# A change to a kernel

A Trainium2 kernel in raw Bass. Each change is traced through the code before it is run; then its result is given, and at the end why.

## The inputs

From the reference program:

~~~python
D_MODEL = 1024
BATCH = 1
SEQ = 512
DEPTH = 2
CHUNK = 64
QBLOCK = 128
HEAD_DIM = 64
EPS = 1e-6
H_FOX = 8
H_CHK = 8
N_LEFT_CHUNKS = 8
BAND = (N_LEFT_CHUNKS + 1) * CHUNK
REL_CLIP = 256
N_REL = CHUNK - 1 + REL_CLIP + 1
FORGET_BIAS = 3.0
H_SB = 8
H_MLA = 8
Q_LORA = 384
KV_LORA = 256
NOPE_DIM = 64
ROPE_DIM = 32
V_DIM = 64
ROPE_THETA = 10000.0
D_FF = 4 * D_MODEL
N_EVEN = (DEPTH + 1) // 2
N_ODD = DEPTH // 2
W_FOX = H_FOX * HEAD_DIM
W_CHK = H_CHK * HEAD_DIM
W_SB = H_SB * HEAD_DIM
W_MLA = H_MLA * V_DIM
SPLIT_AB = [W_FOX, W_FOX, W_FOX, H_FOX, W_CHK, W_CHK, W_CHK]
SPLIT_CD = [W_SB, W_SB, W_SB, Q_LORA, KV_LORA, ROPE_DIM]
IN_AB = sum(SPLIT_AB)
IN_CD = sum(SPLIT_CD)
MIX_AB = W_FOX + W_CHK
MIX_CD = W_SB + W_MLA
DEPTH_2 = 1
NORM_EPS = 1e-6
NEG_INF = -1e30
FORCE_SCORE = 1e9
DIFF_HEADS = 4
DIFF_VDIM = 2 * HEAD_DIM
DIFF_Q_BLOCK = 128
NSA_HEADS = 8
NSA_KV_GROUPS = 2
NSA_HPG = NSA_HEADS // NSA_KV_GROUPS
CMP_LEN = 32
CMP_STRIDE = 16
SEL_LEN = 64
WINDOW = 512
def setup_inputs(seed=0):
    out = dict(first_inputs(seed))
    for name, value in second_inputs(seed + 1).items():
        if name != "x":
            out[name + "_2"] = value
    return out
def setup_inputs(seed=0):
    import zlib
    import numpy as np
    out = dict(_drawn_inputs(seed))
    spreads = {}
    factors = {'rel_bias': 2.786,
     'q_norm': 8.0,
     'kv_norm': 5.384,
     'attn_norm_g_2': 4.949,
     'diff_subln_g_2': 7.46,
     'cmp_pe_k_2': 8.0,
     'cmp_pe_v_2': 3.51,
     'ffn_norm_g_2': 4.114,
     'final_norm_g_2': 2.808}
    for name, (base, spread) in spreads.items():
        noise = np.random.default_rng([zlib.crc32(name.encode()), seed]).standard_normal(out[name].shape)
        drawn = base * np.exp(spread * noise) if base else spread * noise
        out[name] = jnp.asarray(drawn.astype(out[name].dtype))
    for name, factor in factors.items():
        out[name] = (out[name] * factor).astype(out[name].dtype)
    return out
~~~

## The kernel

This version passes the check below. Parts that the changes do not touch are left out, as marked.

~~~python
from contextlib import ExitStack, contextmanager
import numpy as np
import concourse.bass as bass
from concourse import mybir
F32 = mybir.dt.float32
F32R = mybir.dt.float32r
I32 = mybir.dt.int32
ALU = mybir.AluOpType
ACT = mybir.ActivationFunctionType
X = mybir.AxisListType.X
P = 128
S = 512
# ... lines 13 to 95 left out
        for name, by in per.items():
# ... lines 97 to 162 left out
E_ROPE = {}
for h in sorted(E_PLAN):
    for name, p, turn in ends_of(h):
        if name in ROTATED:
            E_ROPE[name, p] = len(E_ROPE) + 1
# ... lines 168 to 178 left out
def build(nc, slabs, x_in, params_in, consts_in, pos1_in, pos2_in, rel_in, lam_in, y_out):
    n_slabs = slabs.shape[0]
    rel_rows = nc.dram_tensor("rel_rows", (8, E_LEN), F32, kind="Internal").ap()
    with ExitStack() as stack:
        def sb(name, shape, dt=F32, scope=stack):
            return scope.enter_context(nc.sbuf_tensor(name, [P] + list(shape), dt))
        def sem(name):
            return stack.enter_context(nc.semaphore(name))
# ... lines 187 to 197 left out
        region = ExitStack()
        q_t, k_t = sb("q_t", [2, S], F32, region), sb("k_t", [2, S], F32, region)
        region.close()
        region = ExitStack()
        QT, KTT = sb("QT", [2, S], F32, region), sb("KT", [2, S], F32, region)
        QM, KM = sb("QM", [2, S], F32, region), sb("KM", [2, S], F32, region)
        region.close()
        hold = stack.enter_context(nc.sbuf_tensor("region_qk", [P, 8 * S], F32))
        del hold
        V, VT = sb("V", [2, NB, P]), sb("VT", [S])
        probs, turned = sb("probs", [2, 2, S]), sb("turned", [2, S])
        tmp = sb("tmp", [4, S])
        small = sb("small", [32])
        top, mass, share = sb("top", [2, 2]), sb("mass", [2, 2]), sb("share", [2, 2])
        wf = sb("wf", [KT, 40], F32R)
        tops, cmp_w, sub_g = sb("tops", [NB, 2]), sb("cmp_w", [NB, 2]), sb("sub_g", [1])
        neg_lam = sb("neg_lam", [1])
        rstd, rstd_in = sb("rstd", [S]), sb("rstd_in", [S])
        gain2 = sb("gain2", [KT])
        region = ExitStack()
        fox = sb("fox", [S], F32R, region)
        fox_of = sb("fox_of", [4, P], F32R, region)
        table, causal_ab = sb("table", [2, 2, S], F32, region), sb("causal_ab", [S], F32, region)
        lam_parts = sb("lam_parts", [S], F32, region)
        region.close()
        region = ExitStack()
        cn_hi, cn_lo = sb("cn_hi", [C_TILES, S], F32R, region), sb("cn_lo", [C_TILES, S], F32R, region)
        kr = sb("kr", [S], F32, region)
        inner = ExitStack()
        c_raw = sb("c_raw", [C_TILES, S], F32, inner)
        inner.close()
        region.close()
        region = ExitStack()
        k_sel, k_win = sb("k_sel", [S], F32, region), sb("k_win", [S], F32, region)
        V_sel, V_win = sb("V_sel", [NB, P], F32, region), sb("V_win", [NB, P], F32, region)
        kcmp, V_cmp = sb("kcmp", [CQ], F32, region), sb("V_cmp", [P], F32, region)
        o_raw = sb("o_raw", [S], F32, region)
        gates = sb("gates", [NB, 24], F32, region)
        sc_c, pc = sb("sc_c", [NB, CQ], F32, region), sb("pc", [NB, CQ], F32, region)
        blk = sb("blk", [CMP_M, CC], F32, region)
        blk_hi, blk_lo = sb("blk_hi", [CMP_M, CC], F32R, region), sb("blk_lo", [CMP_M, CC], F32R, region)
        left = ExitStack()
        x2 = sb("x2", [2, S], F32, left)
        left.close()
        left = ExitStack()
        hs, hx, hidT = sb("hs", [256], F32, left), sb("hx", [2, CC], F32, left), sb("hidT", [2, CC], F32, left)
        left.close()
        region.close()
        region = ExitStack()
        m_first = sb("m_first", [KT, S], F32, region)
        g_b = sb("g_b", [KT, S], F32, region)
        del m_first
        region.close()
        region = ExitStack()
        m_hi, m_lo = sb("m_hi", [KT, S], F32R, region), sb("m_lo", [KT, S], F32R, region)
        region.close()
        hold = stack.enter_context(nc.sbuf_tensor("region_m", [P, 2 * KT * S + 4], F32))
        del hold
        region = ExitStack()
        sq, acc, acc2 = sb("sq", [2, S], F32, region), sb("acc", [S], F32, region), sb("acc2", [S], F32, region)
        region.close()
        region = ExitStack()
        soft = sb("soft", [2, 2, S], F32, region)
        region.close()
        region = ExitStack()
        sq_e, rs = sb("sq_e", [S], F32, region), sb("rs", [S], F32, region)
        pcT = sb("pcT", [2, S], F32, region)
        region.close()
        hold = stack.enter_context(nc.sbuf_tensor("region_n", [P, 4 * S], F32))
        del hold
        ident, ones = consts[:, CO["ident"]], consts[:, CO["ones"]]
        x_landed = [sem(f"x_landed{j}") for j in range(KT)]
        small_landed, pos_landed, params_landed = sem("small_landed"), sem("pos_landed"), sem("params_landed")
        forget_split, forget_full, forget_in = sem("forget_split"), sem("forget_full"), sem("forget_in")
        neg_b_ready, fox_hi, eps_ready = sem("neg_b_ready"), sem("fox_hi"), sem("eps_ready")
        zeros_ready = sem("zeros_ready")
        rel_landed, rel_stored, t_landed = sem("rel_landed"), sem("rel_stored"), sem("t_landed")
        raw_landed = [sem("raw_landed0"), sem("raw_landed1")]
        slab_hi, slab_split = sem("slab_hi"), sem("slab_split")
        gemm_full, gemm_free = sem("gemm_full"), sem("gemm_free")
# ... lines 278 to 284 stand in the diff
        gained_out, y_ready = sem("gained_out"), sem("y_ready")
        angles_ready, sines_ready = sem("angles_ready"), sem("sines_ready")
        gates_soft, lam_in_ready, lam_exp = sem("gates_soft"), sem("lam_sums"), sem("lam_exp")
        h32_ready, w1_used, kr_ready = sem("h32_ready"), sem("w1_used"), sem("kr_ready")
        x2_ready, blk_ready, blk_hi_ready = sem("x2_ready"), sem("blk_ready"), sem("blk_hi_ready")
        logits_ready, pc_exp, pc_ready = sem("logits_ready"), sem("pc_exp"), sem("pc_ready")
        slab_used = sem("slab_used")
        halved, blk_lo_ready = sem("halved"), sem("blk_lo_ready")
        hid_exp, hid_ready, gate_exp = sem("hid_exp"), sem("hid_ready"), sem("gate_exp")
        sub_sq, sub_rstd, sub_scaled = sem("sub_sq"), sem("sub_rstd"), sem("sub_scaled")
        out_copied = sem("out_copied")
        scored, maxed, weighed = sem("scored"), sem("maxed"), sem("weighed")
        shared, evened, flipped = sem("shared"), sem("evened"), sem("flipped")
        taken, valued = sem("taken"), sem("valued")
        norm_full, mean_ready, gate_ready = sem("norm_full"), sem("mean_ready"), sem("gate_ready")
        block = stack.enter_context(nc.Block())
        marks = {}
        @block.sync
        def _(sp):
            sp.dma_start(raw[:, 0, :], slabs[0]).then_inc(raw_landed[0], 16)
            for j in (0, 2, 4, 6):
                sp.dma_start(x[:, j, :], x_in[j * P:(j + 1) * P, :]).then_inc(x_landed[j], 16)
            sp.dma_start(consts[:, :], consts_in).then_inc(small_landed, 16)
            sp.dma_start(raw[:, 1, :], slabs[1]).then_inc(raw_landed[1], 16)
            sp.dma_start(lam_parts[:, 0:256], lam_in.partition_broadcast(P)).then_inc(pos_landed, 16)
            sp.dma_start(turned[0:8, 1, 0:N_REL], rel_in).then_inc(rel_landed, 16)
            for cosine, pos_in in ((cos1, pos1_in), (cos2, pos2_in)):
                sp.dma_start(cosine[:, :].bitcast(I32), pos_in.partition_broadcast(P)).then_inc(pos_landed, 16)
            with sp.Fori(1, n_slabs // 2) as i:
                for j in range(2):
                    sp.wait_ge(slab_split, i * 4 + (2 * j - 2))
                    sp.dma_start(raw[:, j, :], slabs[i * 2 + j]).then_inc(raw_landed[j], 16)
            if n_slabs % 2:
                sp.wait_ge(slab_split, 2 * (n_slabs - 2))
                sp.dma_start(raw[:, 0, :], slabs[n_slabs - 1]).then_inc(raw_landed[0], 16)
            for n in range(0, len(FINAL), 2):
                sp.wait_ge(y_ready, n + 1)
                sp.dma_start(y_rows(y_out, n), x[:, slice(*FINAL[n]), :]).then_inc(y_stored, 16)
            sp.wait_ge(y_stored, 16 * len(FINAL))
        @block.gpsimd
        def _(pool):
            with pool.Fori(0, n_slabs // 2) as i:
                for j in range(2):
                    for k in range(2):
                        part = slice(k * (SLAB // 2), (k + 1) * (SLAB // 2))
                        pool.wait_ge(slab_hi, i * 4 + (2 * j + k + 1))
                        pool.tensor_tensor(w_lo[:, j, part], raw[:, j, part], w_hi[:, j, part].bitcast(F32),
                                           ALU.subtract).then_inc(slab_split, 1)
            if n_slabs % 2:
                for k in range(2):
                    part = slice(k * (SLAB // 2), (k + 1) * (SLAB // 2))
                    pool.wait_ge(slab_hi, 2 * n_slabs + k - 1)
                    pool.tensor_tensor(w_lo[:, 0, part], raw[:, 0, part], w_hi[:, 0, part].bitcast(F32),
                                       ALU.subtract).then_inc(slab_split, 1)
        @block.tensor
        def _(pe):
            c = Counts()
            def open_bank():
                if c.gemm.past(1):
                    pe.wait_ge(gemm_free, c.gemm.at(-1))
                return G[:, c.gemm.slot, :]
            def product(out, kt, width, rhs_hi, rhs_lo, first, last, col=None):
                col = kt * P if col is None else col
                w = slice(col, col + width)
                high, low = w_hi[:, c.slab.slot, w], w_lo[:, c.slab.slot, w]
                pe.matmul(out, high, rhs_hi, start=first, stop=False)
                pe.matmul(out, high, rhs_lo, start=False, stop=False)
                return pe.matmul(out, low, rhs_hi, start=False, stop=last)
            def gemm_slab(hi, lo, tiles=KT, width=P, fresh=0, ready=None):
                bank = open_bank()
                for kt in range(tiles):
                    if kt % 4 == 0:
                        pe.wait_ge(slab_split, c.slab.at(1 + kt // 4, 2))
                    if fresh:
                        pe.wait_ge(act_lo, c.lo.at(kt + 1))
                    last = product(bank[0:width, :], kt, width, hi[:, kt, :], lo[:, kt, :],
                                   kt == 0, kt == tiles - 1)
                last.then_inc(gemm_full, 1)
                c.slab.now += 1
                c.gemm.now += 1
# ... lines 365 to 694 left out
            def e_turn(name, p):
# ... lines 696 to 724 left out
                elif name == "cs":
                    pe.wait_ge(rope_ready, E_ROPE["nq", p])
# ... lines 727 to 741 left out
            def e_scores(s):
# ... lines 743 to 745 left out
                if br == 0:
                    keys, need = KTT[:, p % 2, :], max(E_ROPE["q", p], E_ROPE["k", p])
                else:
                    keys = (k_sel, k_win)[br - 1][:, :]
                    need = max(E_ROPE["nq", p], E_ROPE[("ks", "kw")[br - 1], 0])
                if i == 0:
                    pe.wait_ge(rope_ready, need)
# ... lines 753 to 848 left out
        def _(act):
            c = Counts()
            def split(off=2):
# ... lines 852 to 856 left out
                for k in range(2):
                    part = slice(k * (SLAB // 2), (k + 1) * (SLAB // 2))
                    act.activation(w_hi[:, m % 2, part], raw[:, m % 2, part], ACT.Copy).then_inc(slab_hi, 1)
# ... lines 860 to 885 left out
            def gained(j, gains):
                act.activation(h_hi[:, j, :], x[:, j, :], ACT.Copy, scale=gains[:, j:j + 1]).then_inc(act_hi, 1)
# ... lines 888 to 890 left out
            def round_norm(hi, tiles):
                for j in range(tiles):
                    act.wait_ge(h32_ready, c.h32.at(1))
                    act.activation(hi[:, j, :], tmp[:, j % 2, :], ACT.Copy).then_inc(act_hi, 1)
# ... lines 895 to 939 left out
            def even(s, w, need):
                b = s % 2
                act.wait_ge(shared, need)
                for head in range(2):
                    act.activation(probs[:, b, head, 0:w], probs[:, b, head, 0:w], ACT.Copy,
                                   scale=share[:, b, head:head + 1]).then_inc(evened, 1)
            def mixed(p):
                act.wait_ge(valued, 8 * (p + 1))
                act.activation(u_hi[:, p, :], OB[:, :], ACT.Copy).then_inc(act_hi, 1)
# ... lines 949 to 969 left out
            act.activation(fox[64:72, :], tmp[0:8, 2, :], ACT.Copy).then_inc(fox_hi, 1)
            act.wait_ge(fox_ready, 7)
            act.activation(fox[96:104, :], fox[32:40, :].bitcast(F32), ACT.Copy).then_inc(fox_hi, 1)
# ... lines 973 to 1013 left out
            def mlp(gains, more=None, beside=lambda j: None):
                def up(first):
                    for j in range(8):
# ... lines 1017 to 1020 left out
                        act.activation(u_hi[:, j, :], tmp[:, 2 + (c.gemm.now - 1) % 2, :],
                                       ACT.Copy).then_inc(act_hi, 1)
# ... lines 1023 to 1078 left out
                    act.activation(c_raw[:, 0:2, 0:w], z, ACT.Relu)
                    act.activation(part, part, ACT.Ln, bias=ones[:, 0:1]).then_inc(softened, 1)
            def cd_mixed(p):
                act.wait_ge(valued, 64 + 8 * (p + 1))
                act.activation(u_hi[:, p, :], OB[:, :], ACT.Copy).then_inc(act_hi, 1)
            marks["latent_act"] = marks["slabs_used"] = 0
            cd_products(0, 8)
            rsqrt(rstd_in)
            round_norm(cn_hi, Q_TILES)
            cd_products(8, 16)
            rsqrt(rstd_in)
            round_norm(cn_hi[:, Q_TILES:, :], KV_TILES)
            cd_products(16, CD_AHEAD)
            for s in range(CD_STEPS + 1):
                if s % 4 == 1 and s >= 5:
                    cd_mixed((s - 5) // 4)
                if s <= STICK_STEPS:
                    soften(s)
                if STICK_STEPS <= s < CD_STEPS:
                    weigh(AB_STEPS + s, (s % 4 + 1) * P)
                cd_products(*cd_half(s, 0))
                if STICK_STEPS <= s < CD_STEPS:
                    even(s, (s % 4 + 1) * P, AB_STEPS + s - STICK_STEPS + 1)
                cd_products(*cd_half(s, 1))
            cd_mixed(7)
            c.hi.now += KT
            project_out(gains_of("mlp1"))
            mlp(gain2, gains_of("final1"))
            gemm_slab()
            act.wait_ge(norm_full, c.norm.at(1))
            c.norm.now += 1
            link(act.activation(rstd_in[:, :], OB[:, :], ACT.Ln, bias=small[:, 5:6], scale=1.0 / D))
            act.activation(tmp[:, 2, :], rstd_in[:, :], ACT.Exp, scale=-1.0).then_inc(squared_rstd, 1)
            act.activation(rstd_in[:, :], rstd_in[:, :], ACT.Exp, scale=-0.5).then_inc(rstd_ready, 1)
            c.rstd.now += 1
            act.wait_ge(mean_ready, c.mean.at(1))
            c.mean.now += 1
            c.norm.now += 1
            link(act.activation(rstd[:, :], rstd[:, :], ACT.Ln, bias=small[:, 5:6], scale=1.0 / D))
            act.activation(rstd[:, :], rstd[:, :], ACT.Exp, scale=-0.5).then_inc(rstd_ready, 1)
            c.rstd.now += 1
            def windows(src, kv):
                for g in range(2):
                    rows = slice(64 * g, 64 * g + 64)
                    act.activation(x2[0:64, g, :], src[rows, :], ACT.Copy).then_inc(x2_ready, 1)
                    act.activation(x2[64:128, g, 0:S - 1], src[rows, 1:S], ACT.Copy).then_inc(x2_ready, 1)
            def blocks_high(kv):
                act.wait_ge(blk_ready, kv + 1)
                act.activation(blk_hi[:, :, :], blk[:, :, :], ACT.Copy).then_inc(blk_hi_ready, 1)
            def e_late(name, p):
                if name == "kc":
                    act.wait_ge(rope_ready, E_ROPE["kc", 0])
                    windows(sq_e[:, :], 0)
                elif name == "vc":
                    act.wait_ge(blk_ready, 1)
                    windows(VT[:, :], 1)
                elif name == "ns":
                    act.wait_ge(sub_scaled, p + 1)
                    act.activation(u_hi[:, p, :], sq_e[:, :], ACT.Copy).then_inc(act_hi, 1)
            def e_end(name, p):
                if name == "tk":
                    act.wait_ge(gemm_free, c.gemm.at())
                    act.activation(hidT[:, :, :], hx[:, :, :], ACT.Exp, scale=-1.0).then_inc(hid_exp, 1)
                elif name == "gt":
                    act.wait_ge(gemm_free, c.gemm.at())
                    act.activation(gates[:, :, :], gates[:, :, :], ACT.Exp, scale=-1.0).then_inc(gate_exp, 1)
                elif name == "cs":
                    act.wait_ge(logits_ready, p + 1)
                    act.activation(pc[:, :, :], sc_c[:, :, :], ACT.Exp).then_inc(pc_exp, 1)
                elif name == "ns":
                    act.wait_ge(gemm_free, c.gemm.at())
                    link(act.activation(rs[:, :], rs[:, :], ACT.Ln))
                    act.activation(rs[:, :], rs[:, :], ACT.Exp, scale=-0.5).then_inc(sub_rstd, 1)
            taken_out = {}
            def e_swaps(h):
                for name, p, turn in ends_of(h):
                    if name in ROTATED:
                        n = E_ROPE[name, p]
                        act.wait_ge(gemm_free, taken_out[name, p])
                        if n > 2:
# ... lines 1159 to 1166 stand in the diff
                        blocks_high(0)
                for name, p, turn in ends_of(h - 1):
                    e_late(name, p)
                for name, p, j, n in E_PLAN.get(h, ()):
                    if name == "w1" and j % 4 == 3 and j < n - 1:
                        act.wait_ge(w1_used, 3 * p + j // 4 + 1)
                        split()
                        c.slab.now += 1
                    if j == n - 1:
                        if n == 1:
                            c.gemm.now += 1
                        elif name != "q" or p > 0:
                            gemm_slab()
                        taken_out[name, p] = c.gemm.at()
                        e_end(name, p)
                if h == 11:
                    blocks_high(1)
            def e_square(p):
                act.wait_ge(valued, e_valued(4 * (p + 1)))
                if p >= 1:
                    act.wait_ge(act_lo, marks["e_lo"] + p)
                act.activation(sq_e[:, :], OB[:, :], ACT.Square).then_inc(sub_sq, 1)
                act.activation(o_raw[:, :], OB[:, :], ACT.Copy).then_inc(out_copied, 1)
            def e_halve(s):
                b, w = s % 2, e_step(s)[3]
                act.wait_ge(shared, 48 + s + 1)
                act.activation(probs[:, b, 1, 0:w], probs[:, b, 1, 0:w], ACT.Copy, scale=share[:, b, 1:2]).then_inc(halved, 1)
            def e_mixed(p):
                act.wait_ge(valued, e_valued(DIFF_STEPS + 8 * (p + 1)))
                act.activation(u_hi[:, 4 + p, :], OB[:, :], ACT.Copy).then_inc(act_hi, 1)
            for h in range(-E_AHEAD, 0):
                e_half(h)
                e_swaps(h)
            for s in range(E_STEPS + 1):
                if s % 4 == 1 and 5 <= s <= DIFF_STEPS + 1:
                    e_square((s - 5) // 4)
                if s % 8 == 1 and s > DIFF_STEPS + 8:
                    e_mixed((s - DIFF_STEPS - 9) // 8)
                if s < E_STEPS:
                    weigh(E_BASE + s, e_step(s)[3])
                if s > 0:
                    e_swaps(2 * s - 1)
                e_half(2 * s)
                if s < DIFF_STEPS:
                    e_halve(s)
                elif s < E_STEPS:
                    even(s, e_step(s)[3], 48 + s + 1)
                e_swaps(2 * s)
                e_half(2 * s + 1)
            e_mixed(3)
            c.hi.now += KT
            act.preload_act_table(ACT.Sigmoid)
            for n in range(KT):
                act.activation(g_b[:, n, :], g_b[:, n, :], ACT.Sigmoid).then_inc(gate_ready, 1)
                gemm_slab()
                act.wait_ge(gemm_free, c.gemm.at())
                act.activation(tmp[:, n % 2, :], tmp[:, n % 2, :], ACT.Sigmoid).then_inc(gate_ready, 1)
                c.gate.now += 2
                c.gemm.now += 2
                slab_done()
            act.preload_act_table_set("natural_log_exp_and_others")
            project_out(gains_of("ffn2"))
            def swiglu(tiles, first=False, finish=False):
                for j in range(tiles):
                    gemm_slab()
                    if first and j == 0:
                        rsqrt(rstd)
                        act.preload_act_table(ACT.Silu)
                    act.wait_ge(gemm_free, c.gemm.at())
                    act.activation(tmp[:, j % 2, :], tmp[:, j % 2, :], ACT.Silu).then_inc(gate_ready, 1)
                    c.gate.now += 1
                    gemm_slab()
                    act.wait_ge(h32_ready, c.h32.at(1))
                    c.h32.now += 1
                    act.activation(u_hi[:, j, :], tmp[:, 2 + j % 2, :], ACT.Copy).then_inc(act_hi, 1)
                    c.hi.now += 1
                if finish:
                    act.preload_act_table_set("natural_log_exp_and_others")
                for j in range(KT):
                    if c.slab.now + 2 >= n_slabs:
# ... lines 1247 to 1250 left out
                    if finish:
                        act.wait_ge(gemm_free, c.gemm.at())
                        square(x[:, j, :])
                        act.activation(g_b[:, j, :], x[:, j, :], ACT.Copy,
# ... lines 1255 to 1268 left out
        def _(dve):
# ... lines 1270 to 1605 left out
                dve.wait_ge(act_hi, c.hi.at(p + 1))
                dve.tensor_tensor(u_lo[:, p, :], OB[:, :], u_hi[:, p, :].bitcast(F32),
                                  ALU.subtract).then_inc(act_lo, 1)
            def shared_keys(par):
                dve.wait_ge(scored, 64 + 2 * (12 + 4 * par))
                dve.tensor_copy(KTT[64:96, par, :], kr[0:32, :])
                dve.tensor_copy(KM[64:96, par, :], kr[0:32, :]).then_inc(kr_ready, 1)
            cd_evacuated(0, 8)
            mean(P * Q_TILES, rstd_in)
            norm_tiles(c_raw, "q_norm", cn_hi, cn_lo, Q_TILES)
            cd_evacuated(8, 16)
            mean(P * KV_TILES, rstd_in, 0)
            norm_tiles(c_raw[:, Q_TILES:, :], "kv_norm", cn_hi[:, Q_TILES:, :], cn_lo[:, Q_TILES:, :], KV_TILES)
            wide_mask(c_raw[:, 2, :], "chunk")
            cd_evacuated(16, CD_AHEAD)
            for s in range(CD_STEPS + 1):
                if STICK_STEPS <= s < CD_STEPS:
                    maxima(AB_STEPS + s, (s % 4 + 1) * P, [c_raw[:, 2, S - (s % 4 + 1) * P:S]] * 2)
                if s % 4 == 1 and s > STICK_STEPS:
                    cd_mixed((s - 5) // 4)
                if s <= STICK_STEPS:
                    cd_evacuated(*cd_half(s, 0))
                if s % 4 == 1 and 5 <= s < STICK_STEPS:
                    cd_mixed((s - 5) // 4)
                if s >= 1:
                    cd_take(s - 1)
                if s > STICK_STEPS:
                    cd_evacuated(*cd_half(s, 0))
                if s < STICK_STEPS:
                    stick(s)
                elif s < CD_STEPS:
                    cd_shares(s)
                cd_evacuated(*cd_half(s, 1))
                if s in (11, 15):
                    shared_keys((s - 11) // 4)
            cd_mixed(7)
            c.hi.now += KT
            c.lo.now += KT
            c.gemm.settle(cd_after)
            add_out(gains_of("mlp1"))
            def second_block(j):
                if j == 1:
                    wide_mask(sin1, "causal")
                if j == 3:
                    dve.memset(kcmp[:, :], 0.0)
                    link(dve.memset(V_cmp[:, :], 0.0))
            mlp(gain2, more=True, beside=second_block)
            dve.wait_ge(norm_full, c.norm.at(2))
            dve.wait_ge(squared_rstd, 1)
            dve.tensor_tensor(rstd[:, :], SC[:, 3, :], tmp[:, 2, :], ALU.mult).then_inc(mean_ready, 1)
            c.norm.now += 2
            dve.wait_ge(rstd_ready, c.rstd.at(2))
            c.rstd.now += 2
            link(dve.tensor_tensor(rstd[:, :], rstd[:, :], rstd_in[:, :], ALU.mult))
            for table2 in (cos2, sin2):
                link(dve.tensor_tensor(table2[:, :], table2[:, :], rstd[:, :], ALU.mult))
            link(dve.tensor_scalar(sub_g[:, :], params[:, PC["subln"]], 1.0 - LAM_INIT, None, ALU.mult))
            e_hi, e_lo = c.hi.now, c.lo.now
            window = bass.AP(x2[:, :, :].tensor, 0, [x2[:, :, :].ap[0], [2, CMP_M], [S, 2],
                                                     [CMP_STRIDE, CMP_BLOCKS]])
            def e_blocks(kv):
                dve.wait_ge(x2_ready, 4 * (kv + 1))
                dve.tensor_tensor(
                    blk[:, :, :].rearrange("p m (g c) -> p m g c", g=2), window,
                    params[:, PC[("pe_k", "pe_v")[kv]]].unsqueeze(2).unsqueeze(3).to_broadcast([P, CMP_M, 2, CMP_BLOCKS]),
                    ALU.add).then_inc(blk_ready, 1)
            def e_blocks_low(kv):
                dve.wait_ge(blk_hi_ready, kv + 1)
                dve.tensor_tensor(blk_lo[:, :, :], blk[:, :, :], blk_hi[:, :, :].bitcast(F32),
                                  ALU.subtract).then_inc(blk_lo_ready, 1)
            def e_third(name, p):
                if name == "kc":
                    e_blocks(0)
                elif name == "ns":
                    dve.wait_ge(act_hi, c.hi.at(p + 1))
                    dve.tensor_tensor(u_lo[:, p, :], sq_e[:, :], u_hi[:, p, :].bitcast(F32),
                                      ALU.subtract).then_inc(act_lo, 1)
            def rotated(name, p):
                return {"q": QT[:, p % 2, :], "nq": QT[:, p % 2, :], "k": KTT[:, p % 2, :], "ks": k_sel[:, :],
                        "kw": k_win[:, :], "kc": sq_e[:, :]}[name]
# ... lines 1686 to 1692 stand in the diff
                    dve.wait_ge(hid_exp, p + 1)
                    link(dve.tensor_scalar(hidT[:, :, :], hidT[:, :, :], 1.0, None, ALU.add))
                    link(dve.reciprocal(hidT[:, :, :], hidT[:, :, :]))
                    dve.tensor_tensor(hidT[:, :, :], hidT[:, :, :], hx[:, :, :], ALU.mult).then_inc(hid_ready, 1)
                elif name == "gt":
                    dve.wait_ge(gate_exp, 1)
                    link(dve.tensor_scalar(gates[:, :, :], gates[:, :, :], 1.0, None, ALU.add))
                    link(dve.reciprocal(gates[:, :, :], gates[:, :, :]))
                elif name == "cs":
                    p4 = pc[:, :, :].rearrange("p i (h c) -> p i h c", h=2)
                    keep = consts[:, CO["cmp_keep"]].rearrange("p (i c) -> p i c", i=NB)
                    dve.wait_ge(pc_exp, p + 1)
                    link(dve.tensor_reduce(tops[:, :, :], p4, X, ALU.add))
                    link(dve.reciprocal(cmp_w[:, :, :], tops[:, :, :]))
                    dve.tensor_tensor(cmp_w[:, :, :], cmp_w[:, :, :], gates[:, :, p:p + 5:4], ALU.mult)
                    link(dve.tensor_tensor(p4, p4, keep.unsqueeze(2).to_broadcast([P, NB, 2, 32]), ALU.mult))
                    dve.tensor_tensor(p4, p4, cmp_w[:, :, :].unsqueeze(3).to_broadcast([P, NB, 2, 32]),
                                      ALU.mult).then_inc(pc_ready, 1)
                elif name == "ns":
                    dve.wait_ge(sub_rstd, p + 1)
                    dve.scalar_tensor_tensor(sq_e[:, :], o_raw[:, :], sub_g[:, :], rs[:, :], ALU.mult,
                                             ALU.mult).then_inc(sub_scaled, 1)
            e_banks, e_after = ring((e for h in sorted(E_PLAN) for e in E_PLAN[h]), c.gemm.slot)
            def e_first(name, p, turn):
                bank = G[:, e_banks[name, p], :]
                if name == "v" and p == 1:
                    dve.wait_ge(x2_ready, 8)
                if name == "vt" and p >= 2:
                    dve.wait_ge(valued, e_valued(4 * (p - 1)))
# ... lines 1722 to 1728 stand in the diff
                    scale = QK_SCALE if name in ("q", "nq") else 1.0
                    dve.scalar_tensor_tensor(tmp[:, E_ROPE[name, p] % 2, :], bank, -scale, sin2[:, :], ALU.mult, ALU.mult)
                    last = dve.scalar_tensor_tensor(rotated(name, p), bank, scale, cos2[:, :], ALU.mult, ALU.mult)
                elif name in ("v", "vc", "vs", "vw"):
                    last = dve.tensor_tensor(VT[:, :], bank, rstd[:, :], ALU.mult)
                elif name == "ng":
                    last = dve.tensor_tensor(VT[0:24, :], bank[0:24, :], rstd[0:24, :], ALU.mult)
                elif name == "b":
                    last = dve.tensor_tensor(g_b[:, p, :], bank, rstd[:, :], ALU.mult)
                elif name == "w1":
                    last = dve.tensor_copy(hs[0:CC, :], bank[0:CC, 0:256])
                elif name in ("vt", "vst", "vwt"):
                    last = dve.tensor_copy({"vt": V[:, p % 2, :, :], "vst": V_sel[:, :, :], "vwt": V_win[:, :, :]}[name],
                                           bank)
                elif name == "gt":
                    last = dve.tensor_copy(gates[:, :, :], bank[:, 0:NB * 24])
                elif name == "tk":
                    last = dve.tensor_copy(hx[:, :, :], bank[:, 0:2 * CC])
                elif name == "w2" and p == 0:
                    dve.tensor_copy(kcmp[0:64, 0:CMP_BLOCKS], bank[0:64, 0:CMP_BLOCKS])
                    last = dve.tensor_copy(kcmp[64:128, 32:32 + CMP_BLOCKS], bank[0:64, CMP_BLOCKS:CC])
                elif name == "w2":
                    dve.tensor_copy(V_cmp[0:CMP_BLOCKS, 0:HEAD], bank[0:CMP_BLOCKS, 0:HEAD])
                    last = dve.tensor_copy(V_cmp[32:32 + CMP_BLOCKS, HEAD:P], bank[0:CMP_BLOCKS, HEAD:P])
                elif name == "ns":
                    last = dve.tensor_scalar(rs[:, :], bank, 1.0 / P, EPS, ALU.mult, ALU.add)
                elif name == "cs":
                    neg = consts[:, CO["cmp_neg"]].rearrange("p (i c) -> p i c", i=NB)
                    last = dve.tensor_tensor(sc_c[:, :, :].rearrange("p i (h c) -> p i h c", h=2),
                                             bank[:, 0:NB * CQ].rearrange("p (i h c) -> p i h c", i=NB, h=2),
                                             neg.unsqueeze(2).to_broadcast([P, NB, 2, 32]), ALU.add)
                elif name == "pct":
                    last = dve.tensor_copy(pcT[0:CQ, p % 2, :], bank[0:CQ, :])
                last.then_inc(gemm_free, 1)
                dve.wait_ge(gemm_free, c.gemm.at())
                if name == "cs":
                    s4 = sc_c[:, :, :].rearrange("p i (h c) -> p i h c", h=2)
                    link(dve.tensor_reduce(tops[:, :, :], s4, X, ALU.max))
                    dve.tensor_tensor(s4, s4, tops[:, :, :].unsqueeze(3).to_broadcast([P, NB, 2, 32]),
                                      ALU.subtract).then_inc(logits_ready, 1)
            def e_half(h):
                for name, p, turn in ends_of(h - 3):
                    if name == "kc":
                        e_blocks_low(0)
                for name, p, turn in ends_of(h - 2):
                    e_third(name, p)
                for name, p, turn in ends_of(h - 1):
                    if name not in ROTATED:
                        e_second(name, p)
                for name, p, turn in ends_of(h):
                    e_first(name, p, turn)
                if h == 4:
                    e_blocks(1)
                    link(dve.memset(pcT[64:128, :, :], 0.0))
                if h == 12:
                    e_blocks_low(1)
            def e_take(s):
                p, i, br, w = e_step(s)
                b = s % 2
                dve.wait_ge(flipped, E_BASE + s + 1)
                if s >= 1:
                    dve.wait_ge(valued, e_valued(s))
                if br == 0:
                    last = dve.tensor_copy(turned[:, 0, 0:w], SC[:, 2 * b, 0:w])
                else:
                    last = dve.tensor_copy(turned[:, :, 0:w], SC[:, 2 * b:2 * b + 2, 0:w])
                last.then_inc(taken, 1)
            def e_shares(s):
                p, i, br, w = e_step(s)
                b = s % 2
                dve.wait_ge(weighed, 96 + 2 * (s + 1))
                link(dve.reciprocal(share[:, b, :], mass[:, b, :]))
                if br == 0:
                    last = dve.tensor_scalar(share[:, b, 1:2], share[:, b, 1:2], neg_lam[:, :], None, ALU.mult)
                else:
                    at = 8 * br + p
                    last = dve.tensor_tensor(share[:, b, :], share[:, b, :], gates[:, i, at:at + 5:4], ALU.mult)
                last.then_inc(shared, 1)
            def e_combine(s):
                b, w = s % 2, e_step(s)[3]
# ... lines 1809 to 2010 left out
~~~

## The check

Each version is built for the chip and then run in the instruction-level simulator with its race detector on. The run must end, and the outputs must be finite and agree with the reference within bounds. A version can fail by a data race, a semaphore race, a deadlock, NaN or inf, wrong values, a read of memory that it has not written, or a refusal by the build. The simulator fills memory that was never written with NaN and refuses most reads of bytes that still belong to an earlier tile.

## Change 1, to the kernel above

~~~diff
--- before.py
+++ after.py
@@ -278,7 +278,7 @@
         act_hi, act_lo = sem("act_hi"), sem("act_lo")
         sq_ready, acc_ready, softened = sem("sq_ready"), sem("acc_ready"), sem("softened")
         rstd_ready, squared_rstd = sem("rstd_ready"), sem("squared_rstd")
-        swapped, rope_ready = sem("swapped"), sem("rope_ready")
+        swapped, rope_ready = [sem("swapped0"), sem("swapped1")], sem("rope_ready")
         dve_step, act_step = sem("dve_step"), sem("act_step")
         rel_ready, masks_ready, fox_ready = sem("rel_ready"), sem("masks_ready"), sem("fox_ready")
         t_ready, y_stored = sem("t_ready"), sem("y_stored")
@@ -1159,8 +1159,7 @@
                             act.wait_ge(rope_ready, n - 2)
                         for r in range(0, P, 32):
                             o = r ^ 32
-                            last = act.activation(tmp[r:r + 32, 2 + n % 2, :], tmp[o:o + 32, n % 2, :], ACT.Copy)
-                        last.then_inc(swapped, 1)
+                            act.dma_start(tmp[r:r + 32, 2 + n % 2, :], tmp[o:o + 32, n % 2, :]).then_inc(swapped[n % 2], 16)
             def e_half(h):
                 for name, p, turn in ends_of(h - 2):
                     if name == "kc":
@@ -1686,7 +1685,7 @@
             def e_second(name, p):
                 if name in ROTATED:
                     n = E_ROPE[name, p]
-                    dve.wait_ge(swapped, n)
+                    dve.wait_ge(swapped[n % 2], 64 * ((n + 1) // 2))
                     dst = rotated(name, p)
                     dve.tensor_tensor(dst, dst, tmp[:, 2 + n % 2, :], ALU.add).then_inc(rope_ready, 1)
                 elif name == "tk":
@@ -1722,7 +1721,8 @@
                 if name == "pct" and p >= 2:
                     dve.wait_ge(valued, e_valued(DIFF_STEPS + 8 * (p - 1)))
                 if name in ROTATED and E_ROPE[name, p] > 2:
-                    dve.wait_ge(swapped, E_ROPE[name, p] - 2)
+                    n = E_ROPE[name, p] - 2
+                    dve.wait_ge(swapped[n % 2], 64 * ((n + 1) // 2))
                 dve.wait_ge(gemm_full, c.gemm.at(1))
                 c.gemm.now += 1
                 if name in ROTATED:
~~~

### Trace

1. The diff, in order.
 - Semaphores: `swapped` becomes a list of two; `rope_ready` keeps its place.
 - ACT, `e_swaps`: four `activation` copies from `tmp[o:o+32, n%2]` to `tmp[r:r+32, 2+n%2]` with one increment become four DMAs on the ACT queue, each adding 16 to `swapped[n % 2]`.
 - DVE, `e_second`: the wait becomes `64 * ((n + 1) // 2)` on `swapped[n % 2]`.
 - DVE, `e_first`: the guard for tile n-2 has the same form.

2. Count check. `E_ROPE` numbers from 1. n=1: semaphore 1, wait 64, and four DMAs give 64. n=2: semaphore 0, wait 64. n=3: semaphore 1, wait 128, second odd swap. n=8: semaphore 0, wait 256, fourth even swap. With q, nq and k for four pairs plus ks, kw and kc, the last would be n=15: wait 512, eighth odd swap. In general n odd is swap (n+1)/2 and n even is swap n/2, both equal to `(n+1)//2`. Each wait demands every increment issued so far on its semaphore.

3. Can a partial sum of several DMAs meet a wait? The Trainium skill's page on DMA warns that two DMAs in flight on one semaphore can fill each other's counts. Inside one swap, 64 is the full sum of the four, so no subset reaches it. Across swaps, swap n+2 must not add before either the wait for n has passed or all of swap n's increments have been made. ACT waits `rope_ready` at (n+2)-2 = n before issuing it, and that increment comes from the add in `e_second` that follows the wait for n. The parity split keeps n+1 on the other semaphore.

4. The same question for the `e_first` guard. For tile 3 it waits for swap 1, value 64 on semaphore 1. Swap 3 cannot start earlier, because ACT waits `gemm_free` at `taken_out[name, p]`, which the end of that same `e_first` raises. For tile 2 there is no guard, and slot 0 has no earlier swap. The rebinding of `n` inside `e_first` is harmless: later lines use `E_ROPE[name, p]` directly.

5. DMA source. DVE writes `tmp[:, n%2]`, then `last` writes the rotated destination and increments `gemm_free`. ACT's sequencer waits for that value before the DMA is issued, so its read is ordered. The next write of that slot is by tile n+2, behind the full count for n. Both sides close.

6. DMA destination. `tmp[:, 2+n%2]` was last read by the add of n-2. The wait on `rope_ready` orders the DMA after it, and since that add itself waited for all of swap n-2, two DMA writes of one slot are ordered as well.

7. First trips have no `rope_ready` wait, and ACT program order does not protect against ACT's own unfinished accesses. Swap 2 writes slot 2. ACT wrote it with `Exp`, `squared_rstd`; DVE waits on that, reads it and raises `mean_ready`, and ACT waits on `mean_ready`. Swap 1 writes slot 3. Its earlier ACT use is the copy to `u_hi` in `mlp`, counted by `act_hi`. The matching DVE `u_lo` lines of `mlp` are left out, but the residual product needs both halves before `norm_full`, which precedes `mean_ready`. The chain therefore goes through other engines.

8. Last trips. After the last rotated tile, DVE's `e_second` has met the full count, so no DMA is outstanding. ACT's Sigmoid on `tmp[:, n%2]` follows a `gemm_free` raised later by DVE. The lines of `e_combine` are left out; its conflicts with the slots cannot be traced.

9. Operands. Source and destination are both float32 SBUF, 32 partitions by 512, with no cast or transpose, so the ACT queue's hardware descriptor generation is allowed. r = 0, 32, 64, 96 pair with o = 32, 0, 96, 64: all 128 rows are written, and source and destination slots differ. Each engine gets few descriptors, far below 65,535.

10. Other users of `swapped`. The old waits began at 1 in this phase, so no earlier phase could have incremented it. All printed uses were changed. One extra semaphore is a small growth.

11. Liveness. DVE waits for DMAs whose ACT predecessors are the same `gemm_free` and `rope_ready` waits as before; completion comes from the DMA engines, needing nothing further from ACT. No new cycle appears.

12. Forecast: no fault was found. The riskiest new access is the DMA write into `tmp[:, 2 + n % 2, :]`, which `act.wait_ge(rope_ready, n - 2)` closes, with the `mean_ready` chain for the first two.

Verdict before the run: it passes the check (chance of passing: 88 in 100).

### Result

The version passed the check. It also gave the right result on a Trainium2 chip.

## Why change 1 passed

A near version failed with a semaphore race:

~~~text
SemaphoreRace: DVE (I-14198) waits for semaphore $134 swapped >= 64, which can be met by Activation (I-11172) (incremented it to 16), Activation (I-11173) (incremented it to 32), Activation (I-11174) (incremented it to 48), Activation (I-11175) (incremented it to 64) and also by Activation (I-11175) (incremented it to 64), Activation (I-11181) (incremented it to 80), Activation (I-11182) (incremented it to 96), Activation (I-11183) (incremented it to 112): on hardware the wait may pass after either.
~~~

From that version to this one:

~~~diff
--- before.py
+++ after.py
@@ -279,5 +279,5 @@
         sq_ready, acc_ready, softened = sem("sq_ready"), sem("acc_ready"), sem("softened")
         rstd_ready, squared_rstd = sem("rstd_ready"), sem("squared_rstd")
-        swapped, rope_ready = sem("swapped"), sem("rope_ready")
+        swapped, rope_ready = [sem("swapped0"), sem("swapped1")], sem("rope_ready")
         dve_step, act_step = sem("dve_step"), sem("act_step")
         rel_ready, masks_ready, fox_ready = sem("rel_ready"), sem("masks_ready"), sem("fox_ready")
@@ -1160,5 +1160,5 @@
                         for r in range(0, P, 32):
                             o = r ^ 32
-                            act.dma_start(tmp[r:r + 32, 2 + n % 2, :], tmp[o:o + 32, n % 2, :]).then_inc(swapped, 16)
+                            act.dma_start(tmp[r:r + 32, 2 + n % 2, :], tmp[o:o + 32, n % 2, :]).then_inc(swapped[n % 2], 16)
             def e_half(h):
                 for name, p, turn in ends_of(h - 2):
@@ -1686,5 +1686,5 @@
                 if name in ROTATED:
                     n = E_ROPE[name, p]
-                    dve.wait_ge(swapped, 64 * n)
+                    dve.wait_ge(swapped[n % 2], 64 * ((n + 1) // 2))
                     dst = rotated(name, p)
                     dve.tensor_tensor(dst, dst, tmp[:, 2 + n % 2, :], ALU.add).then_inc(rope_ready, 1)
@@ -1722,5 +1722,6 @@
                     dve.wait_ge(valued, e_valued(DIFF_STEPS + 8 * (p - 1)))
                 if name in ROTATED and E_ROPE[name, p] > 2:
-                    dve.wait_ge(swapped, 64 * (E_ROPE[name, p] - 2))
+                    n = E_ROPE[name, p] - 2
+                    dve.wait_ge(swapped[n % 2], 64 * ((n + 1) // 2))
                 dve.wait_ge(gemm_full, c.gemm.at(1))
                 c.gemm.now += 1
~~~

The change could most easily have broken in how DMA increments are counted. Each rotation issues four DMAs of 16, and rotation n+1 can be issued before DVE's wait for rotation n has passed: `act.wait_ge(rope_ready, n - 2)` holds a swap back only behind the add of two rotations earlier.

With one `swapped` semaphore, the message shows `>= 64` reachable by I-11172 to I-11175, or by I-11175 with I-11181, I-11182 and I-11183. Those three carry the count to 112, so they are increments of the following swap. In the second set, three of the first four DMAs need not have landed.

`swapped[n % 2]` puts neighbouring rotations on different semaphores. Rotation n+2 shares the semaphore of n, but its DMAs wait for `rope_ready` at n. That increment comes from the add behind `dve.wait_ge(swapped[n % 2], 64 * ((n + 1) // 2))`. At each such wait every increment issued on that semaphore is needed: 64 for n=1 and n=2, 128 for n=3 and n=4.

The deciding rule is in the DMA skill page, which says two DMAs in flight on one semaphore can satisfy a wait before the earlier data has landed. The message reports the same hazard.

The trace in hindsight. Step 3 decided it: "The parity split keeps n+1 on the other semaphore", together with the `rope_ready` wait for n+2.

Step 4 is right that `taken_out` holds back swap n+2 until the end of the matching `e_first`, which follows its guard.

Step 2's list of rotated tiles, and so its n=15 and wait 512, is a guess: `ROTATED` and the plan are left out. The formula holds for any n. Steps 7, 8 and 10 rest partly on left-out lines: the `mlp` residual, `e_combine`, and uses of `swapped` elsewhere.

The simulator pass settles the races and deadlock for this build. The chip run shows a right result there, not that every timing is safe.

To carry over. To carry over: when engine copies become several DMAs on one counted semaphore and a wait asks for the sum of the earlier group alone, check that no later group can add to it before either the wait for the earlier group's full sum has passed or all of the earlier group's increments have been made; if one can, hold the later group back or, as here, give groups in flight together separate semaphores.
